# A change to a kernel

A Trainium2 kernel in raw Bass. Each change is traced through the code before it is run; then its result is given, and at the end why.

## The inputs

From the reference program:

~~~python
D_MODEL = 1024
BATCH = 1
SEQ = 1024
DEPTH = 2
GRID_W = 64
CTX_LEN = 256
Q_BLOCK = 128
ROPE_BASE = 10000.0
RMS_EPS = 1e-6
LN_EPS = 1e-5
MLA_HEADS = 8
MLA_Q_LORA = 384
MLA_KV_LORA = 256
MLA_NOPE = 64
MLA_ROPE = 32
MLA_V = 64
MLA_QK = MLA_NOPE + MLA_ROPE
MLA_SCALE = MLA_QK ** -0.5
HEAD_DIM = 64
GQA_HEADS = 8
GQA_KV_HEADS = 2
GQA_GROUP = GQA_HEADS // GQA_KV_HEADS
GQA_SCALE = HEAD_DIM ** -0.5
MIX_WIDTH = MLA_HEADS * MLA_V + GQA_HEADS * HEAD_DIM
IN_SPLITS = (MLA_Q_LORA,
             MLA_Q_LORA + MLA_KV_LORA,
             MLA_Q_LORA + MLA_KV_LORA + MLA_ROPE,
             MLA_Q_LORA + MLA_KV_LORA + MLA_ROPE + GQA_HEADS * HEAD_DIM,
             MLA_Q_LORA + MLA_KV_LORA + MLA_ROPE + (GQA_HEADS + GQA_KV_HEADS) * HEAD_DIM)
IN_COLS = MLA_Q_LORA + MLA_KV_LORA + MLA_ROPE + (GQA_HEADS + 2 * GQA_KV_HEADS) * HEAD_DIM
N_GROUPS = 4
EXPERTS_PER_GROUP = 8
N_EXPERTS = N_GROUPS * EXPERTS_PER_GROUP
TOP_K = 2
D_FF_EXPERT = 512
MOE_BLOCK = 128
def setup_inputs(seed: int = 0) -> dict:
    key = jax.random.key(seed)
    ks = jax.random.split(key, 26)
    f32 = jnp.float32
    L, D = DEPTH, D_MODEL
    def nrm(k, shape, scale):
        return jax.random.normal(k, shape, f32) * scale
    return {
        "x": nrm(ks[0], (BATCH, SEQ, D), 1.0),
        "c": nrm(ks[1], (BATCH, D), 1.0),
        "ctx": nrm(ks[2], (BATCH, CTX_LEN, D), 1.0),
        "c_ctx": nrm(ks[3], (D,), 1.0),
        "w_ada": nrm(ks[4], (L, D, 6 * D), D ** -0.5),
        "b_ada": nrm(ks[5], (L, 6 * D), 0.02),
        "w_in": nrm(ks[6], (L, D, IN_COLS), D ** -0.5),
        "g_q_a": 1.0 + nrm(ks[7], (L, MLA_Q_LORA), 0.02),
        "w_q_b": nrm(ks[8], (L, MLA_Q_LORA, MLA_HEADS * MLA_QK), MLA_Q_LORA ** -0.5),
        "g_kv_a": 1.0 + nrm(ks[9], (L, MLA_KV_LORA), 0.02),
        "w_kv_b": nrm(ks[10], (L, MLA_KV_LORA, MLA_HEADS * (MLA_NOPE + MLA_V)), MLA_KV_LORA ** -0.5),
        "g_gqa_q": 1.0 + nrm(ks[11], (L, HEAD_DIM), 0.02),
        "g_gqa_k": 1.0 + nrm(ks[12], (L, HEAD_DIM), 0.02),
        "w_o": nrm(ks[13], (L, MIX_WIDTH, D), MIX_WIDTH ** -0.5 * BETA),
        "ln1_g": 1.0 + nrm(ks[14], (L, D), 0.02),
        "ln1_b": nrm(ks[15], (L, D), 0.02),
        "w_router_grp": nrm(ks[16], (L, D, N_GROUPS), D ** -0.5),
        "b_router_grp": nrm(ks[17], (L, N_GROUPS), 0.01),
        "w_router_exp": nrm(ks[18], (L, D, N_EXPERTS), D ** -0.5),
        "b_router_exp": nrm(ks[19], (L, N_EXPERTS), 0.01),
        "w_gate": nrm(ks[20], (L, N_EXPERTS, D, D_FF_EXPERT), D ** -0.5),
        "w_up": nrm(ks[21], (L, N_EXPERTS, D, D_FF_EXPERT), D ** -0.5),
        "w_down": nrm(ks[22], (L, N_EXPERTS, D_FF_EXPERT, D), D_FF_EXPERT ** -0.5 * BETA),
        "ln2_g": 1.0 + nrm(ks[23], (L, D), 0.02),
        "ln2_b": nrm(ks[24], (L, D), 0.02),
    }
def setup_inputs(seed=0):
    import zlib
    import numpy as np
    out = dict(_drawn_inputs(seed))
    spreads = {}
    factors = {'ctx': 4.284,
     'g_q_a': 8.0,
     'g_kv_a': 8.0,
     'g_gqa_q': 8.0,
     'g_gqa_k': 8.0,
     'b_router_grp': 8.0,
     'b_router_exp': 6.266}
    for name, (base, spread) in spreads.items():
        noise = np.random.default_rng([zlib.crc32(name.encode()), seed]).standard_normal(out[name].shape)
        drawn = base * np.exp(spread * noise) if base else spread * noise
        out[name] = __import__('jax').numpy.asarray(drawn.astype(out[name].dtype))
    for name, factor in factors.items():
        out[name] = (out[name] * factor).astype(out[name].dtype)
    return out
~~~

## The kernel

This version passes the check below. Parts that the changes do not touch are left out, as marked.

~~~python
import numpy as np
import concourse.bass as bass
from concourse import mybir
from contextlib import ExitStack, contextmanager
F32 = mybir.dt.float32
I32 = mybir.dt.int32
F32R = mybir.dt.float32r
ALU = mybir.AluOpType
ACT = mybir.ActivationFunctionType
AX = mybir.AxisListType
P = 128
D = 1024
# ... lines 13 to 15 left out
KC = D // P
CT = CTX // P
LT = SEQ // P
NT = CT + LT
# ... lines 20 to 23 left out
H_MLA, QLORA, KVLORA, NOPE, ROPE, VD = 8, 384, 256, 64, 32, 64
QK = NOPE + ROPE
# ... lines 26 to 33 left out
Z_ALL = Z_V + H_KV * HD
NGRP, PER, NE, TOPK, FF = 4, 8, 32, 2, 512
# ... lines 36 to 43 left out
        self.eng, self.sem, self.base, self.n = eng, sem, 0, 0
    def start(self, base):
        self.base, self.n = base, 0
# ... lines 47 to 61 left out
def modulation(nc, A, S):
    NW, BUF = 512, 3
    with ExitStack() as cx:
# ... lines 65 to 81 left out
        def _(sp):
            for layer in range(DEPTH):
                w = A["w_ada"][layer].rearrange("(p a) n -> p a n", a=KC)
                with sp.Fori(0, per) as i:
                    for u in range(BUF):
                        if layer:
                            sp.wait_ge(mm_done, (i + layer * per - 1) * BUF + u + 1)
                            sp.dma_start(wt[:, u], w[:, :, bass.ds((i * BUF + u) * NW, NW)]).then_inc(w_full[u], 16)
                        else:
                            sp.wait_ge(mm_done, i * BUF)
                            sp.dma_start(wt[:, u], w[:, :, bass.ds((i * BUF + u) * NW, NW)]).then_inc(w_full[u], 16)
# ... lines 93 to 96 left out
        def _(act):
            act.dma_start(ccol[:, 0, :], A["c_ctx"].rearrange("(p a) -> p a", a=KC)).then_inc(small, 16)
            act.dma_start(ccol[:, 1, :], A["c"][0].rearrange("(p a) -> p a", a=KC)).then_inc(small, 16)
# ... lines 100 to 129 left out
def projections(nc, A, S, C, layer):
    last_layer = layer == DEPTH - 1
    ZW = Z_ALL // 3
    with ExitStack() as cx:
        new_semaphore = cx.enter_context(semaphores(nc))
        def sb(name, shape, dt=F32):
            return cx.enter_context(nc.sbuf_tensor(f"{name}{layer}", shape, dt))
        def sem(name):
            return new_semaphore(f"{name}{layer}")
        w_in = sb("w_in", [P, KC, Z_ALL])
# ... lines 140 to 146 left out
        hT = sb("hT", [P, KC, P])
# ... lines 148 to 152 left out
        qa = sb("qa", [P, 5, P])
        qaT = sb("qaT", [P, 5, P])
        q_tok = sb("q_tok", [P, H_MLA + 1, QK])
        k_tok = sb("k_tok", [P, H_MLA, QK])
# ... lines 157 to 171 left out
        zp = cx.enter_context(nc.psum_tensor(f"zp{layer}", [P, 3, 512], F32))
        up = cx.enter_context(nc.psum_tensor(f"up{layer}", [P, 3, 512], F32))
        w_loaded, x_loaded = sem("w_loaded"), sem("x_loaded")
# ... lines 175 to 183 left out
        PRE, A2, B1 = 8, 5, 16
# ... lines 185 to 187 left out
        def _(sp):
            def load_x(t):
                sp.dma_start(xt[:, :], S["x_s"].rearrange("(t p) n -> t p n", p=P)[bass.ds(t, 1)]
                             .rearrange("a p n -> p (a n)")).then_inc(x_loaded, 16)
            def store(t, ends=0):
                for b in range(2):
                    sp.wait_ge(freed[b], 1 + 6 * t + 6 - ends)
                for n in range(2):
                    sp.dma_start(S["q_mla"][bass.ds(t, 1), n].rearrange("a p h n -> p (a h) n"),
                                 qT[n][:, :, :].bitcast(F32)).then_inc(q_stored, 16)
                    sp.dma_start(S["k_mla"][n, :, :, bass.ds(t * P, P)], kT[n][:, :, :].bitcast(F32)).then_inc(q_stored, 16)
                sp.dma_start(S["q_gqa"][bass.ds(t, 1)].rearrange("a p h n -> p (a h) n"), gqT[:, :, :].bitcast(F32)).then_inc(q_stored, 16)
                sp.dma_start(S["k_gqa"][:, :, bass.ds(t * P, P)], gkT[:, :, :].bitcast(F32)).then_inc(q_stored, 16)
# ... lines 201 to 206 left out
            sp.dma_start(w_in[:, :, :], w).then_inc(w_loaded, 16)
            sp.dma_start(w_q[:, :, :], A["w_q_b"][layer].rearrange("(a p) n -> p a n", p=P)).then_inc(w_loaded, 16)
            sp.dma_start(w_kv[:, :, :], A["w_kv_b"][layer].rearrange("(a p) n -> p a n", p=P)).then_inc(w_loaded, 16)
# ... lines 210 to 219 left out
        def _(pool):
# ... lines 221 to 229 left out
            if layer == 0:
                nc.gpsimd.memset(C["zeros"][:, :], 0.0).then_inc(pool_step, 1)
                pool.wait_ge(pool_step, 1)
                pool.dma_start(S["xb"].rearrange("(b p) n -> p b n", p=P),
                               C["zeros"][:, :].unsqueeze(1).to_broadcast([P, NBP + 1, D])).then_inc(C["xb_zeroed"], 16)
            with pool.Fori(0, NT) as t:
# ... lines 236 to 243 left out
        def _(act):
            def part_a1(t, g):
                act.wait_ge(t_full, g + 1)
                act.wait_ge(z_full, 3 * t)
                for k in range(4):
                    ins = nc.scalar.activation(hT[:, k, :], tp[0][:, k, :], ACT.Identity,
                                               bias=modt[:, bass.ds(t, 1), 0, k:k + 1].rearrange("p a b -> p (a b)"),
                                               scale=modt[:, bass.ds(t, 1), 1, k:k + 1].rearrange("p a b -> p (a b)"))
                ins.then_inc(freed[0], 1)
            def part_a2(t):
                act.wait_ge(z_full, 3 * t + 1)
                nc.scalar.activation(z[:, 0:ZW], zp[:, 0, 0:ZW], ACT.Copy).then_inc(z_act, 1)
                act.wait_ge(z_act, t + 1)
                act.wait_ge(z_out, 2 * t + 1)
                nc.scalar.activation(junk[:, 0:QLORA], z[:, 0:QLORA], ACT.Square, scale=QLORA ** -0.5,
                                     accum_out=ms[:, 0:1]).then_inc(act_step, 1)
                act.wait_ge(act_step, 2 * t + 1)
                nc.scalar.activation(junk[:, 0:KVLORA], z[:, QLORA:Z_KR], ACT.Square, scale=KVLORA ** -0.5,
                                     accum_out=ms[:, 1:2]).then_inc(act_step, 1)
                act.wait_ge(norm_out, t + 1)
                nc.scalar.activation(qa[:, 0:3, :].rearrange("p a n -> p (a n)"), z[:, 0:QLORA], ACT.Copy,
                                     scale=rstd[:, 0:1])
                nc.scalar.activation(qa[:, 3:5, :].rearrange("p a n -> p (a n)"), z[:, QLORA:Z_KR], ACT.Copy,
                                     scale=rstd[:, 1:2]).then_inc(qa_ready, 1)
            def part_b1(t, g):
                act.wait_ge(t_full, g + 3)
                act.wait_ge(up_full, 4 * t)
                nc.scalar.activation(qaT[:, 0:3, :], tp[0][:, 0:3, :], ACT.Copy).then_inc(freed[0], 1)
                for n in range(2):
                    act.wait_ge(up_full, 4 * t + n + 1)
                    nc.scalar.activation(q_tok[:, 4 * n:4 * n + 4, :], up[:, n, 0:4 * QK].rearrange("p (h d) -> p h d", h=4),
                                         ACT.Copy, scale=MLA_SCALE).then_inc(up_act, 1)
                act.wait_ge(up_full, 4 * t + 3)
                kv = up[:, 2, :].rearrange("p (h d) -> p h d", h=4)
                nc.scalar.activation(k_tok[:, 0:4, 0:NOPE], kv[:, :, 0:NOPE], ACT.Copy)
                act.wait_ge(q_stored, 16 * NST * t)
                nc.scalar.activation(v[:, 0:4 * VD].rearrange("p (h d) -> p h d", h=4),
                                     kv[:, :, NOPE:NOPE + VD], ACT.Copy).then_inc(up_act, 1)
                act.wait_ge(dve_step, PRE + A2 + 6 + t * (A2 + B1))
                nc.scalar.activation(gq2[:, :, 0, :], g_tok[:, 0:H_GQA, :], ACT.Copy)
                nc.scalar.activation(gk2[:, 0, :, :, :], g_tok[:, H_GQA:G_ALL, :].unsqueeze(2).to_broadcast([P, H_KV, 2, HD]),
                                     ACT.Copy).then_inc(g_hi, 1)
            def part_b2(t, g):
                act.wait_ge(q_stored, 16 * NST * t)
                for n, dst in enumerate((kT, kT, qT, qT)):
                    act.wait_ge(t_full, g + 5 + n)
                    h0 = 4 * (n % 2)
                    nc.scalar.activation(dst[0][:, h0:h0 + 4, :], tp[n % 2][0:QK, :, :], ACT.Copy).then_inc(hi_done, 1)
                act.wait_ge(t_full, g + 9)
                nc.scalar.activation(gqT[:, 0:4, :], tp[0][:, :, :], ACT.Copy).then_inc(freed[0], 1)
                act.wait_ge(t_full, g + 11)
                nc.scalar.activation(gkT[:, 0:2, :], tp[0][:, 0:2, :], ACT.Copy).then_inc(freed[0], 1)
            act.wait_ge(prep, 128)
            nc.scalar.activation(modt[:, 0:CT], mod[:, 0:1].to_broadcast([P, CT, 2, KC]), ACT.Copy)
# ... lines 298 to 310 stand in the diff
        def _(dve):
            ch = Chain(dve, dve_step)
            def turn(dst, src, heads, half, table, tile):
                w = 4 * half
                cos = table[:, bass.ds(tile, 1), 0, :].to_broadcast([P, heads, w])
                sin = table[:, bass.ds(tile, 1), 1, :].to_broadcast([P, heads, w])
# ... lines 317 to 325 left out
            def part_a1(t, g):
                dve.wait_ge(t_full, g + 2)
                dve.wait_ge(z_full, 3 * t)
                for k in range(4, KC):
                    ins = nc.vector.tensor_scalar(hT[:, k, :], tp[1][:, k - 4, :],
                                                  modt[:, bass.ds(t, 1), 1, k:k + 1].rearrange("p a b -> p (a b)"),
                                                  modt[:, bass.ds(t, 1), 0, k:k + 1].rearrange("p a b -> p (a b)"),
                                                  ALU.mult, ALU.add)
                ins.then_inc(freed[1], 1)
            def part_b1(t, g):
# ... lines 336 to 340 left out
                r = q_tok[:, :, NOPE:QK]
# ... lines 342 to 344 left out
                nc.vector.tensor_copy(k_tok[:, 4:8, 0:NOPE], kv[:, :, 0:NOPE])
# ... lines 346 to 353 left out
                ch.link(nc.vector.tensor_copy(k_tok[:, :, NOPE:QK],
                                              q_tok[:, H_MLA:H_MLA + 1, NOPE:QK].to_broadcast([P, H_MLA, ROPE])))
            def part_a2(t):
                for n in (1, 2):
                    dve.wait_ge(z_full, 3 * t + n + 1)
                    nc.vector.tensor_copy(z[:, n * ZW:(n + 1) * ZW], zp[:, n, 0:ZW]).then_inc(z_out, 1)
                dve.wait_ge(z_out, 2 * t + 2)
                zg = z[:, Z_G:Z_V].rearrange("p (h d) -> p h d", d=HD)
                ch.link(nc.vector.scalar_tensor_tensor(sq[:, :, :], zg, 1.0 / HD, zg, ALU.mult, ALU.mult))
                nc.vector.tensor_reduce(ms[:, 2:2 + G_ALL], sq[:, :, :], AX.X, ALU.add).then_inc(norm_in, 1)
                ch.step(nc.vector.tensor_copy(vg[:, :], z[:, Z_V:Z_ALL]))
                ch.step(nc.vector.tensor_copy(q_tok[:, H_MLA, NOPE:QK], z[:, Z_KR:Z_G]))
                dve.wait_ge(norm_out, t + 1)
                ch.link(nc.vector.tensor_tensor(gn[:, :, :], zg,
                                                rstd[:, 2:2 + G_ALL].unsqueeze(2).to_broadcast([P, G_ALL, HD]), ALU.mult))
                ch.link(nc.vector.tensor_tensor(gn[:, :, :], gn[:, :, :], g_row[:, :, :], ALU.mult))
            def part_b2(t, g):
                dve.wait_ge(q_stored, 16 * NST * t)
                for n, dst in enumerate((kT, kT, qT, qT)):
                    h0 = 4 * (n % 2)
                    dve.wait_ge(hi_done, 4 * t + n + 1)
                    nc.vector.tensor_tensor(dst[1][:, h0:h0 + 4, :], tp[n % 2][0:QK, :, :],
# ... lines 376 to 386 left out
            dve.wait_ge(w_loaded, 48)
            dve.wait_ge(t_loaded, 32)
            for k in range(3):
                ch.step(nc.vector.tensor_scalar(w_q[:, k, :], w_q[:, k, :], g_col[:, k:k + 1], None, ALU.mult))
# ... lines 391 to 410 stand in the diff
        def _(pe):
            ident = C["ident"]
            def bank_free(b, n):
                pe.wait_ge(freed[b], n)
            def part_x(t, taken):
                pe.wait_ge(x_loaded, 16 * (t + 1))
                for b in range(2):
                    bank_free(b, taken)
# ... lines 419 to 446 stand in the diff
                for n in range(2):
                    if n == 0:
# ... lines 449 to 454 left out
                bank_free(1, taken + 1)
                for n, b in ((0, 2), (1, 0)):
                    if n == 1:
                        pe.wait_ge(up_act, 3 * t + 1)
                    for k in range(2):
# ... lines 460 to 486 stand in the diff
            part_heads(NT - 1, taken + 1)
def load_keys_values(nc, S, KV, sp):
# ... lines 489 to 495 left out
def attention(nc, S, C, KV, layer, tiles, kb, name):
# ... lines 497 to 500 left out
    assert GRP[-1][1] == kb
# ... lines 502 to 504 left out
    with ExitStack() as cx:
        new_semaphore = cx.enter_context(semaphores(nc))
        def sb(n, shape, dt=F32):
            return cx.enter_context(nc.sbuf_tensor(f"{n}_{name}{layer}", shape, dt))
        def sem(n):
            return new_semaphore(f"{n}_{name}{layer}")
        qm = [sb(f"qm{n}", [QK, 2, H_MLA, P], F32R) for n in range(2)]
# ... lines 512 to 518 left out
        ot = sb("ot", [P, 2, P])
# ... lines 520 to 533 left out
        def _(sp):
            def q_rows(t, n):
                return S["q_mla"][bass.ds(2 * t + first, 2), n].rearrange("a p h n -> p a h n")
            def body(t):
                if not isinstance(t, int):
                    sp.wait_ge(s_full, STEPS * (t - 1) + 2 * H_MLA)
                for n in range(2):
                    for a in range(2):
                        sp.dma_start(qm[n][:, a].bitcast(F32), S["q_mla"][bass.ds(2 * t + (first + a), 1), n]
                                     .rearrange("a p h n -> p (a h) n")).then_inc(qm_loaded, 16)
                if not isinstance(t, int):
                    sp.wait_ge(s_full, STEPS * t)
                for a in range(2):
                    sp.dma_start(qg[:, a].bitcast(F32), S["q_gqa"][bass.ds(2 * t + (first + a), 1)]
                                 .rearrange("a p h n -> p (a h) n")).then_inc(qg_loaded, 16)
                if isinstance(t, int) and KV["fresh"]:
                    load_keys_values(nc, S, KV, sp)
            body(0)
            if turns > 1:
                with sp.Fori(1, turns) as t:
# ... lines 554 to 634 left out
        def _(act):
# ... lines 636 to 641 left out
            def spread(t, unit):
                act.wait_ge(r_full, UNITS * t + unit + 1)
                act.wait_ge(o_out, UNITS * t + unit)
                nc.scalar.activation(rb[:, :], op[:, 1, :], ACT.Copy).then_inc(r_out, 1)
            with act.Fori(0, turns) as t:
                exponential(t, 0)
                for n in range(STEPS):
# ... lines 649 to 652 left out
                    if NG == 3:
# ... lines 654 to 657 left out
                        nc.scalar.activation(pt[:, unit % 2, lo:hi, hh, a * P:(a + 1) * P], tp[:, 0:hi - lo, :],
                                             ACT.Copy).then_inc(t_act, 1)
# ... lines 660 to 706 left out
        def _(pool):
            with pool.Fori(0, turns) as t:
                for unit in range(UNITS):
                    pool.wait_ge(o_out, UNITS * t + unit + 1)
                    for a in range(2):
                        pool.dma_start(S["o_s"][bass.ds(2 * t + (first + a), 1), :, unit, :].rearrange("a p n -> p (a n)"),
                                       ot[:, a, :]).then_inc(o_stored, 16)
# ... lines 714 to 728 left out
def mix_and_route(nc, A, S, C, LG, layer, stream):
# ... lines 730 to 733 left out
    with ExitStack() as cx:
        new_semaphore = cx.enter_context(semaphores(nc))
        def sb(n, shape):
            return cx.enter_context(nc.sbuf_tensor(f"mr_{n}_{name}", shape, F32))
        def sem(n):
            return new_semaphore(f"mr_{n}_{name}")
        w_o = sb("w_o", [P, KC, D])
        w_r = sb("w_r", [P, KC, NR])
        b_r = sb("b_r", [P, NR])
        bc = sb("bc", [P, 5, D])
        ot = sb("ot", [P, KC, P])
        xt = sb("xt", [P, D])
        oT = sb("oT", [P, KC, P])
# ... lines 747 to 749 left out
        hT = sb("hT", [P, KC, P])
# ... lines 751 to 755 left out
        tp = [cx.enter_context(nc.psum_tensor(f"mr_tp{b}_{name}", [P, 4, P], F32)) for b in range(2)]
        mp = cx.enter_context(nc.psum_tensor(f"mr_mp_{name}", [P, D], F32))
# ... lines 758 to 764 stand in the diff
        block = cx.enter_context(nc.Block())
        STEPS = 9
        def row(ap, t):
            return ap.rearrange("(t p) n -> t p n", p=P)[bass.ds(t + first, 1)].rearrange("a p n -> p (a n)")
        @block.sync
        def _(sp):
            def load(t):
                sp.dma_start(ot[:, :, :], S["o_s"][bass.ds(t + first, 1)].rearrange("a p c n -> p (a c) n")).then_inc(o_loaded, 16)
# ... lines 773 to 780 stand in the diff
            for n, part in enumerate((2, 3, 4)):
                c0 = layer * 6 * D + part * D
# ... lines 783 to 789 left out
            with pool.Fori(0, n_tiles) as t:
                pool_rstd(nc, pool, C, mv, veps, rstd, mv_ready, eps_done, rstd_ready, t)
        @block.scalar
        def _(act):
# ... lines 794 to 800 stand in the diff
            def load_x(t):
                act.dma_start(xt[:, :], row(S["x_s"], t)).then_inc(x_loaded, 16)
# ... lines 803 to 808 left out
            take_o(0)
            with act.Fori(1, n_tiles) as t:
                take_o(t)
# ... lines 812 to 819 left out
        def _(pe):
            def groups(src, t_taken):
                for b in range(2):
                    pe.wait_ge(t_act if b == 0 else t_dve, t_taken)
                    for k in range(4):
# ... lines 825 to 833 stand in the diff
                        ins = nc.tensor.matmul(mp[:, n * 512:(n + 1) * 512], oT[:, k, :], w_o[:, k, n * 512:(n + 1) * 512],
                                               start=(k == 0), stop=(k == KC - 1))
                    ins.then_inc(mix_full, 1)
            def route(t, taken):
                pe.wait_ge(h_ready, t + 1)
                groups(h, taken)
                pe.wait_ge(t_act, taken + 1)
                pe.wait_ge(t_dve, taken + 1)
                for k in range(KC):
                    ins = nc.tensor.matmul(rp[:, 0:NR], hT[:, k, :], w_r[:, k, :], start=(k == 0), stop=(k == KC - 1))
                ins.then_inc(r_full, 1)
            pe.wait_ge(w_loaded, 16)
# ... lines 846 to 848 left out
            with pe.Fori(1, n_tiles) as t:
                mix(t)
                route(t - 1, t - 1)
            route(n_tiles - 1, n_tiles - 1)
# ... lines 853 to 862 stand in the diff
            def norm(t):
                ch.start(1 + STEPS * t)
                for n in range(2):
                    dve.wait_ge(mix_full, 2 * t + n + 1)
# ... lines 867 to 869 left out
                dve.wait_ge(x_loaded, 16 * (t + 1))
# ... lines 871 to 880 left out
                assert ch.n == STEPS - 1
                nc.vector.tensor_tensor(h[:, :], h[:, :], bc[:, 1, :], ALU.add).then_inc(h_ready, 1)
            def logits(t):
                dve.wait_ge(r_full, t + 1)
                ch.step(nc.vector.tensor_tensor(LG[:, bass.ds(t + first, 1), :].rearrange("p a n -> p (a n)"), rp[:, 0:NR],
# ... lines 886 to 895 stand in the diff
                norm(t)
            take_h(n_tiles - 1)
            ch.start(STEPS * n_tiles)
            logits(n_tiles - 1)
def routing(nc, S, C, R, layer):
    t0 = 0 if layer < DEPTH - 1 else CT
    nt = NT - t0
    nb = n_blocks(nt)
    MAXB = nt
    with ExitStack() as cx:
        new_semaphore = cx.enter_context(semaphores(nc))
        def sb(n, shape, dt=F32):
            return cx.enter_context(nc.sbuf_tensor(f"rt_{n}{layer}", shape, dt))
        def sem(n):
            return new_semaphore(f"rt_{n}{layer}")
        T = {k: sb(f"t_{k}", list(C["dram"][k].shape)) for k in ("rev", "edges", "block_no", "upto")}
# ... lines 912 to 921 left out
        oh = [sb(f"oh{k}", [P, nt, PER]) for k in range(TOPK)]
        sel = sb("sel", [P, nt, NGRP, PER])
        leg = sb("leg", [P, nt, PER])
        E = [sb(f"E{k}", [P, nt, NGRP, PER]) for k in range(TOPK)]
# ... lines 926 to 942 left out
        def _(sp):
            for k, tile in T.items():
                sp.dma_start(tile[(slice(None),) * len(tile.shape)], C["dram"][k]).then_inc(tables, 16)
# ... lines 946 to 963 left out
        def _(dve):
# ... lines 965 to 1014 left out
            for k in range(TOPK):
# ... lines 1016 to 1026 left out
        def _(pool):
            pool.wait_ge(h_loaded, 16)
            for k in range(TOPK):
                pool.wait_ge(idx_ready, k + 1)
                for t in range(nt):
                    pool.indirect_dma_start(S["xb"][:, :], bass.IndirectOffsetOnAxis(R["idx"][:, k, t:t + 1], 0),
                                            h[:, t, :], None, bounds_check=S["xb"].shape[0] - 1).then_inc(scattered, 16)
            pool.wait_ge(scattered, 16 * TOPK * nt)
def experts(nc, A, S, C, R, layer):
    nb = n_blocks(NT if layer < DEPTH - 1 else LT)
    turns = (nb + 1) // 2
    FC = FF // P
    with ExitStack() as cx:
        new_semaphore = cx.enter_context(semaphores(nc))
        def sb(n, shape):
            return cx.enter_context(nc.sbuf_tensor(f"ex_{n}{layer}", shape, F32))
        def sem(n):
            return new_semaphore(f"ex_{n}{layer}")
        wg = sb("wg", [P, 2, KC, FF])
        wu = sb("wu", [P, 2, KC, FF])
        wd = sb("wd", [P, 2, FC, D])
        xb = sb("xb", [P, 2, D])
        xT = sb("xT", [P, KC, P])
        sg = sb("sg", [P, FF])
        hm = sb("hm", [P, FF])
        hT = sb("hT", [P, FC, P])
# ... lines 1053 to 1055 left out
        gp = cx.enter_context(nc.psum_tensor(f"ex_gp{layer}", [P, FF], F32))
        vp = cx.enter_context(nc.psum_tensor(f"ex_vp{layer}", [P, FF], F32))
        yp = cx.enter_context(nc.psum_tensor(f"ex_yp{layer}", [P, D], F32))
# ... lines 1059 to 1065 stand in the diff
            return eng.value_load(R["blk"][0:1, 0:1], min_val=1, max_val=nb)
        @block.sync
        def _(sp):
            n = filled(sp)
            with sp.Fori(0, turns) as i:
                for u in range(2):
# ... lines 1072 to 1081 stand in the diff
        @block.gpsimd
        def _(pool):
            n = filled(pool)
            rows = S["xb"].rearrange("(b p) n -> b p n", p=P)
            pool.dma_start(xb[:, 0, :], rows[0]).then_inc(x_loaded[0], 16)
            with pool.Fori(0, turns) as i:
                for u in range(2):
                    b = 2 * i + u
                    with pool.If(b < n):
                        pool.wait_ge(x_turned, 2 * b)
                        pool.dma_start(xb[:, 1 - u, :], rows[bass.ds(b + 1, 1)].rearrange("a p n -> p (a n)")).then_inc(x_loaded[1 - u], 16)
                        pool.wait_ge(y_act, b + 1)
                        pool.wait_ge(y_dve, b + 1)
                        pool.dma_start(rows[bass.ds(b, 1)].rearrange("a p n -> p (a n)"), y[:, :]).then_inc(y_stored, 16)
            pool.wait_ge(y_stored, n * 16)
        @block.tensor
        def _(pe):
            def turn_x(u, loads, b):
                pe.wait_ge(x_loaded[u], 16 * loads)
                for k in range(2):
                    pe.wait_ge(xT_act if k == 0 else xT_dve, b)
                    for c in range(4):
                        ins = nc.tensor.transpose(tx[k][:, c, :], xb[:, u, bass.ts(4 * k + c, P)], C["ident"][:, :])
# ... lines 1105 to 1107 left out
            with pe.Fori(0, turns) as i:
                for u in range(2):
                    b = 2 * i + u
                    with pe.If(b < n):
# ... lines 1112 to 1115 left out
                        for k in range(KC):
                            ins = nc.tensor.matmul(gp[:, :], xT[:, k, :], wg[:, u, k, :], start=(k == 0), stop=(k == KC - 1))
# ... lines 1118 to 1120 left out
                        for k in range(KC):
                            ins = nc.tensor.matmul(vp[:, :], xT[:, k, :], wu[:, u, k, :], start=(k == 0), stop=(k == KC - 1))
# ... lines 1123 to 1125 left out
                        pe.wait_ge(hT_ready, b)
                        for c in range(FC):
                            ins = nc.tensor.transpose(th[:, c, :], hm[:, bass.ts(c, P)], C["ident"][:, :])
                        ins.then_inc(h_turned, 1)
                        pe.wait_ge(hT_ready, b + 1)
                        pe.wait_ge(d_loaded[u], 16 * (i + 1))
                        pe.wait_ge(y_act, b)
                        pe.wait_ge(y_dve, b)
                        for m in range(2):
# ... lines 1135 to 1141 stand in the diff
                act.wait_ge(x_turned, 2 * b + 1)
                nc.scalar.activation(xT[:, 0:4, :], tx[0][:, :, :], ACT.Copy).then_inc(xT_act, 1)
            n = filled(act)
            take_x(0)
            with act.Fori(0, turns) as i:
                for u in range(2):
                    b = 2 * i + u
                    with act.If(b < n):
                        act.wait_ge(g_full, b + 1)
# ... lines 1151 to 1157 stand in the diff
        def _(dve):
            def take_x(b):
                dve.wait_ge(x_turned, 2 * b + 2)
# ... lines 1161 to 1163 left out
            with dve.Fori(0, turns) as i:
                for u in range(2):
                    b = 2 * i + u
                    with dve.If(b < n):
                        dve.wait_ge(u_full, b + 1)
                        dve.wait_ge(silu_done, b + 1)
                        dve.wait_ge(h_turned, b)
                        nc.vector.tensor_tensor(hm[:, :], sg[:, :], vp[:, :], ALU.mult).then_inc(hm_ready, 1)
# ... lines 1172 to 1178 stand in the diff
    last = layer == DEPTH - 1
    t0 = CT if last else 0
    nt = NT - t0
    with ExitStack() as cx:
        new_semaphore = cx.enter_context(semaphores(nc))
        def sb(n, shape):
            return cx.enter_context(nc.sbuf_tensor(f"cb_{n}{layer}", shape, F32))
        def sem(n):
            return new_semaphore(f"cb_{n}{layer}")
        y = [sb(f"y{k}", [P, nt, D]) for k in range(TOPK)]
# ... lines 1189 to 1192 left out
        stats = sb("stats", [P, 2, 6])
        mv = sb("mv", [P, 2])
# ... lines 1195 to 1201 stand in the diff
        STEPS = 7
        @block.gpsimd
        def _(pool):
            for t in range(nt):
# ... lines 1206 to 1213 stand in the diff
            c0 = layer * 6 * D + 5 * D
            sp.dma_start(bc[:, 0, :], S["ada"][0, c0:c0 + D].partition_broadcast(P)).then_inc(w_loaded, 16)
            sp.dma_start(bc[:, 1, :], S["ada"][1, c0:c0 + D].partition_broadcast(P)).then_inc(w_loaded, 16)
            sp.dma_start(bc[:, 2, :], A["ln2_g"][layer].partition_broadcast(P)).then_inc(w_loaded, 16)
            sp.dma_start(bc[:, 3, :], A["ln2_b"][layer].partition_broadcast(P)).then_inc(w_loaded, 16)
            xs = S["x_s"].rearrange("(t p) n -> t p n", p=P)
            dst = (out[0] if last else S["x_s"]).rearrange("(t p) n -> t p n", p=P)
            with sp.Fori(0, nt) as t:
                sp.wait_ge(x_used, t)
                sp.dma_start(xt[:, :], xs[bass.ds(t + t0, 1)].rearrange("a p n -> p (a n)")).then_inc(x_loaded, 16)
                sp.wait_ge(x2_ready, t + 1)
                sp.dma_start(dst[bass.ds(t, 1)].rearrange("a p n -> p (a n)"), x2[:, :]).then_inc(out_stored, 16)
            sp.wait_ge(out_stored, 16 * nt)
        @block.vector
# ... lines 1228 to 1240 stand in the diff
                    ya, yc = (y[k][:, bass.ds(t, 1), :].rearrange("p a n -> p (a n)") for k in range(TOPK))
                    ch.link(nc.vector.tensor_scalar(u[:, :], ya, w[0], None, ALU.mult))
                    ch.link(nc.vector.scalar_tensor_tensor(u[:, :], yc, w[1], u[:, :], ALU.mult, ALU.add))
                    ch.link(nc.vector.tensor_tensor(u[:, :], u[:, :], bc[:, gate, :], ALU.mult))
                    dve.wait_ge(x_loaded, 16 * (t + 1))
# ... lines 1246 to 1254 left out
                    assert ch.n == STEPS
CONSTS = ("ident", "tri", "ones", "mhalf", "eps")
def backbone(nc, A, consts, out, stop=None):
    S = {}
    def dram(name, shape):
        S[name] = nc.dram_tensor(name, shape, F32, kind="Internal").ap()
    dram("x_s", [NT * P, D])
    dram("h_s", [NT * P, D])
    dram("o_s", [NT, P, KC, P])
    dram("ada", [2, DEPTH * 6 * D])
    dram("q_mla", [NT, 2, QK, H_MLA, P])
    dram("q_gqa", [NT, P, H_GQA, P])
    dram("k_mla", [2, QK, H_MLA, NT * P])
    dram("k_gqa", [P, 2 * H_KV, NT * P])
    dram("v_s", [NT * P, (H_MLA + H_KV) * VD])
    dram("xb", [(NBP + 1) * P, D])
    with ExitStack() as cx:
        C = {k: cx.enter_context(nc.sbuf_tensor(f"c_{k}", list(consts[k].shape), F32)) for k in CONSTS}
        C["dram"] = consts
        C["xb_zeroed"] = cx.enter_context(nc.semaphore("xb_zeroed"))
        R = {"lg": cx.enter_context(nc.sbuf_tensor("logits", [P, NT, NGRP + NE], F32)),
             "wt": cx.enter_context(nc.sbuf_tensor("weights", [P, TOPK, NT], F32)),
             "idx": cx.enter_context(nc.sbuf_tensor("slots", [P, TOPK, NT], I32)),
             "blk": cx.enter_context(nc.sbuf_tensor("blocks", [P, NB + 3], I32))}
        loaded = cx.enter_context(nc.semaphore("consts_loaded"))
        with nc.Block() as block:
            @block.sync
            def _(sp):
                for k in CONSTS:
                    n = len(consts[k].shape)
# ... lines 1285 to 1290 left out
        for layer in range(DEPTH):
# ... lines 1292 to 1296 left out
            with ExitStack() as kx:
                new_semaphore = kx.enter_context(semaphores(nc))
                KV = {"k_mla": [kx.enter_context(nc.sbuf_tensor(f"k_mla{n}_{layer}", [QK, H_MLA, NT * P], F32R)) for n in range(2)],
                      "k_gqa": kx.enter_context(nc.sbuf_tensor(f"k_gqa{layer}", [P, 2 * H_KV, NT * P], F32R)),
                      "v": kx.enter_context(nc.sbuf_tensor(f"v_all{layer}", [P, NT, (H_MLA + H_KV) * VD], F32)),
# ... lines 1302 to 1370 left out
~~~

## The check

Each version is built for the chip and then run in the instruction-level simulator with its race detector on. The run must end, and the outputs must be finite and agree with the reference within bounds. A version can fail by a data race, a semaphore race, a deadlock, NaN or inf, wrong values, a read of memory that it has not written, or a refusal by the build. The simulator fills memory that was never written with NaN and refuses most reads of bytes that still belong to an earlier tile.

## Change 1, to the kernel above

~~~diff
--- before.py
+++ after.py
@@ -298,13 +298,13 @@
             nc.scalar.activation(modt[:, CT:NT], mod[:, 1:2].to_broadcast([P, LT, 2, KC]), ACT.Copy).then_inc(modt_ready, 1)
             act.wait_ge(dve_step, PRE)
             part_a1(0, 0)
-            part_a2(0)
             with act.Fori(1, NT) as t:
                 g = 2 + TG * (t - 1)
                 part_a1(t, g)
+                part_a2(t - 1)
                 part_b1(t - 1, g)
-                part_a2(t)
                 part_b2(t - 1, g)
+            part_a2(NT - 1)
             part_b1(NT - 1, 2 + TG * (NT - 1) - 2)
             part_b2(NT - 1, 2 + TG * (NT - 1) - 2)
         @block.vector
@@ -391,20 +391,18 @@
             for k in range(2):
                 ch.step(nc.vector.tensor_scalar(w_kv[:, k, :], w_kv[:, k, :], g_col[:, 3 + k:4 + k], None, ALU.mult))
             assert ch.n == PRE
-            ch.start(PRE)
             part_a1(0, 0)
-            part_a2(0)
-            assert ch.n == A2
             with dve.Fori(1, NT) as t:
                 g = 2 + TG * (t - 1)
-                ch.start((t - 1) * (A2 + B1) + (PRE + A2))
+                ch.start((t - 1) * (A2 + B1) + PRE)
                 part_a1(t, g)
+                part_a2(t - 1)
+                assert ch.n == A2
                 part_b1(t - 1, g)
-                assert ch.n == B1
-                part_a2(t)
                 assert ch.n == A2 + B1
                 part_b2(t - 1, g)
-            ch.start(PRE + A2 + (NT - 1) * (A2 + B1))
+            ch.start(PRE + (NT - 1) * (A2 + B1))
+            part_a2(NT - 1)
             part_b1(NT - 1, 2 + TG * (NT - 1) - 2)
             part_b2(NT - 1, 2 + TG * (NT - 1) - 2)
         @block.tensor
@@ -419,28 +417,32 @@
                     for k in range(4):
                         ins = nc.tensor.transpose(tp[b][:, k, :], xt[:, bass.ts(4 * b + k, P)], ident[:, :])
                     ins.then_inc(t_full, 1)
-            def groups(t, jobs, taken):
+            def groups(jobs, taken, between=None):
                 for n, job in enumerate(jobs):
                     b = n % 2
                     bank_free(b, taken + n // 2)
                     for k, (src, rows) in enumerate(job):
                         ins = nc.tensor.transpose(tp[b][0:rows, k, :], src, ident[:, :])
                     ins.then_inc(t_full, 1)
-            def part_z(t, taken):
-                bank_free(0, taken + 1)
-                bank_free(1, taken + 1)
-                for n in range(3):
+                    if between:
+                        between(n)
+            def part_z(t, n, taken=None, chunks=range(KC)):
+                if taken is not None:
+                    bank_free(0, taken + 1)
+                    bank_free(1, taken + 1)
+                if 0 in chunks:
                     if n == 0:
                         pe.wait_ge(z_act, t)
                     else:
                         pe.wait_ge(z_out, 2 * t)
-                    for k in range(KC):
-                        ins = nc.tensor.matmul(zp[:, n, 0:ZW], hT[:, k, :], w_in[:, k, n * ZW:(n + 1) * ZW],
-                                               start=(k == 0), stop=(k == KC - 1))
+                for k in chunks:
+                    ins = nc.tensor.matmul(zp[:, n, 0:ZW], hT[:, k, :], w_in[:, k, n * ZW:(n + 1) * ZW],
+                                           start=(k == 0), stop=(k == KC - 1))
+                if KC - 1 in chunks:
                     ins.then_inc(z_full, 1)
             def part_b1(t, taken):
                 pe.wait_ge(qa_ready, t + 1)
-                groups(t, [[(qa[:, k, :], P) for k in range(3)], [(qa[:, k, :], P) for k in (3, 4)]], taken)
+                groups([[(qa[:, k, :], P) for k in range(3)], [(qa[:, k, :], P) for k in (3, 4)]], taken)
             def part_up(t, taken):
                 bank_free(0, taken + 1)
                 HW = 4 * QK
@@ -460,27 +462,29 @@
                         ins = nc.tensor.matmul(up[:, b, :], qaT[:, 3 + k, :], w_kv[:, k, n * 512:(n + 1) * 512],
                                                start=(k == 0), stop=(k == 1))
                     ins.then_inc(up_full, 1)
-            def part_heads(t, taken):
+            def part_heads(t, taken, between=None):
                 pe.wait_ge(dve_step, PRE + A2 + B1 + t * (A2 + B1))
                 pe.wait_ge(up_act, 3 * t + 3)
                 pe.wait_ge(up_dve, t + 1)
                 gg = gq2[:, :, :, :].bitcast(F32).rearrange("p h a d -> p (h a d)")
                 kk = gk2[:, :, :, :, :].bitcast(F32).rearrange("p a h b d -> p (a h b d)")
-                groups(t, [[(k_tok[:, h, :], QK) for h in range(4)], [(k_tok[:, h, :], QK) for h in range(4, 8)],
+                groups([[(k_tok[:, h, :], QK) for h in range(4)], [(k_tok[:, h, :], QK) for h in range(4, 8)],
                            [(q_tok[:, h, :], QK) for h in range(4)], [(q_tok[:, h, :], QK) for h in range(4, 8)],
                            [(gg[:, bass.ts(j, P)], P) for j in range(4)], [(gg[:, bass.ts(j, P)], P) for j in range(4, 8)],
-                           [(kk[:, bass.ts(j, P)], P) for j in range(2)], [(kk[:, bass.ts(j, P)], P) for j in range(2, 4)]], taken)
+                           [(kk[:, bass.ts(j, P)], P) for j in range(2)], [(kk[:, bass.ts(j, P)], P) for j in range(2, 4)]], taken, between)
             pe.wait_ge(dve_step, PRE)
             pe.wait_ge(w_loaded, 48)
             part_x(0, 0)
-            part_z(0, 0)
+            for n in range(3):
+                part_z(0, n, 0 if n == 0 else None)
             with pe.Fori(1, NT) as t:
                 taken = 1 + 6 * (t - 1)
                 part_x(t, taken)
+                part_z(t, 0, taken)
                 part_b1(t - 1, taken + 1)
                 part_up(t - 1, taken + 1)
-                part_z(t, taken)
-                part_heads(t - 1, taken + 2)
+                part_z(t, 1)
+                part_heads(t - 1, taken + 2, lambda k: part_z(t, 2, chunks=[k]))
             taken = 1 + 6 * (NT - 1)
             part_b1(NT - 1, taken)
             part_up(NT - 1, taken)
@@ -758,7 +762,7 @@
         rp = cx.enter_context(nc.psum_tensor(f"mr_rp_{name}", [P, 512], F32))
         w_loaded, v_loaded, o_loaded, x_loaded = sem("w_loaded"), sem("v_loaded"), sem("o_loaded"), sem("x_loaded")
         t_full, t_act, t_dve = sem("t_full"), sem("t_act"), sem("t_dve")
-        o_taken = [sem("o_taken_act"), sem("o_taken_dve")]
+        o_taken = sem("o_taken")
         mix_full, r_full, steps = sem("mix_full"), sem("r_full"), sem("steps")
         mv_ready, eps_done, rstd_ready = sem("mv_ready"), sem("eps_done"), sem("rstd_ready")
         x1_ready, h_ready, out_stored = sem("x1_ready"), sem("h_ready"), sem("out_stored")
@@ -773,8 +777,7 @@
             load(0)
             sp.dma_start(w_o[:, :, :], A["w_o"][layer].rearrange("(a p) n -> p a n", p=P)).then_inc(w_loaded, 16)
             with sp.Fori(1, n_tiles) as t:
-                for e in o_taken:
-                    sp.wait_ge(e, t)
+                sp.wait_ge(o_taken, t)
                 load(t)
         @block.gpsimd
         def _(pool):
@@ -794,7 +797,7 @@
             def take_o(t):
                 act.wait_ge(o_loaded, 16 * (t + 1))
                 act.wait_ge(mix_full, 2 * t)
-                nc.scalar.activation(oT[:, 0:4, :], ot[:, 0:4, :], ACT.Copy).then_inc(o_taken[0], 1)
+                nc.scalar.activation(oT[:, :, :], ot[:, :, :], ACT.Copy).then_inc(o_taken, 1)
             def take_h(t):
                 act.wait_ge(t_full, 2 * t + 1)
                 nc.scalar.activation(hT[:, 0:4, :], tp[0][:, :, :], ACT.Copy).then_inc(t_act, 1)
@@ -825,9 +828,8 @@
                         ins = nc.tensor.transpose(tp[b][:, k, :], src[:, bass.ts(4 * b + k, P)], C["ident"][:, :])
                     ins.then_inc(t_full, 1)
             def mix(t):
-                for e in o_taken:
-                    pe.wait_ge(e, t + 1)
-                if not isinstance(t, int):
+                pe.wait_ge(o_taken, t + 1)
+                if not (isinstance(t, int) and t == 0):
                     pe.wait_ge(steps, STEPS * (t - 1) + 3)
                 for n in range(2):
                     for k in range(KC):
@@ -853,10 +855,6 @@
         @block.vector
         def _(dve):
             ch = Chain(dve, steps)
-            def take_o(t):
-                dve.wait_ge(o_loaded, 16 * (t + 1))
-                dve.wait_ge(mix_full, 2 * t)
-                nc.vector.tensor_copy(oT[:, 4:8, :], ot[:, 4:8, :]).then_inc(o_taken[1], 1)
             def take_h(t):
                 dve.wait_ge(t_full, 2 * t + 2)
                 nc.vector.tensor_copy(hT[:, 4:8, :], tp[1][:, :, :]).then_inc(t_dve, 1)
@@ -886,10 +884,8 @@
                                                 b_r[:, :], ALU.add))
             dve.wait_ge(v_loaded, 144)
             ch.link(nc.vector.tensor_scalar(bc[:, 2, :], bc[:, 2, :], 1.0, None, ALU.add))
-            take_o(0)
             norm(0)
             with dve.Fori(1, n_tiles) as t:
-                take_o(t)
                 take_h(t - 1)
                 ch.start(STEPS * t)
                 logits(t - 1)
@@ -1059,7 +1055,7 @@
         g_loaded, u_loaded, d_loaded, x_loaded = ([sem(f"{n}_loaded{u}") for u in range(2)] for n in "gudx")
         x_turned, xT_act, xT_dve = sem("x_turned"), sem("xT_act"), sem("xT_dve")
         g_full, u_full, silu_done, hm_ready = sem("g_full"), sem("u_full"), sem("silu_done"), sem("hm_ready")
-        h_turned, hT_ready, y_full = sem("h_turned"), sem("hT_ready"), sem("y_full")
+        h_turned, hT_ready, y_full = sem("h_turned"), sem("hT_ready"), [sem("y_full0"), sem("y_full1")]
         y_act, y_dve, y_stored = sem("y_act"), sem("y_dve"), sem("y_stored")
         block = cx.enter_context(nc.Block())
         def filled(eng):
@@ -1072,10 +1068,8 @@
                     b = 2 * i + u
                     with sp.If(b < n):
                         e = sp.value_load(R["blk"][0:1, bass.ds(b + 1, 1)], min_val=0, max_val=NE - 1)
-                        sp.wait_ge(y_full, 2 * i)
                         w = [A[k][layer][bass.ds(e, 1)].rearrange("e (a p) n -> p (e a) n", p=P) for k in ("w_gate", "w_up", "w_down")]
-                        if u:
-                            sp.wait_ge(y_full, 2 * i)
+                        sp.wait_ge(y_full[u], i)
                         sp.dma_start(wg[:, u], w[0]).then_inc(g_loaded[u], 16)
                         sp.dma_start(wu[:, u], w[1]).then_inc(u_loaded[u], 16)
                         sp.dma_start(wd[:, u], w[2]).then_inc(d_loaded[u], 16)
@@ -1135,7 +1129,7 @@
                             for c in range(FC):
                                 ins = nc.tensor.matmul(yp[:, m * 512:(m + 1) * 512], hT[:, c, :], wd[:, u, c, m * 512:(m + 1) * 512],
                                                        start=(c == 0), stop=(c == FC - 1))
-                        ins.then_inc(y_full, 1)
+                        ins.then_inc(y_full[u], 1)
         @block.scalar
         def _(act):
             def take_x(b):
@@ -1151,7 +1145,7 @@
                         act.wait_ge(hm_ready, b)
                         nc.scalar.activation(sg[:, :], gp[:, :], ACT.Silu).then_inc(silu_done, 1)
                         take_x(b + 1)
-                        act.wait_ge(y_full, b + 1)
+                        act.wait_ge(y_full[u], i + 1)
                         act.wait_ge(y_stored, 16 * b)
                         nc.scalar.activation(y[:, 0:512], yp[:, 0:512], ACT.Copy).then_inc(y_act, 1)
         @block.vector
@@ -1172,7 +1166,7 @@
                         take_x(b + 1)
                         dve.wait_ge(h_turned, b + 1)
                         nc.vector.tensor_copy(hT[:, :, :], th[:, :, :]).then_inc(hT_ready, 1)
-                        dve.wait_ge(y_full, b + 1)
+                        dve.wait_ge(y_full[u], i + 1)
                         dve.wait_ge(y_stored, 16 * b)
                         nc.vector.tensor_copy(y[:, 512:D], yp[:, 512:D]).then_inc(y_dve, 1)
 def combine(nc, A, S, C, R, layer, out):
@@ -1195,7 +1189,7 @@
         veps = sb("veps", [P, 1])
         rstd = sb("rstd", [P, 1])
         filler = sb("filler", [P, 1])
-        gathered, w_loaded, x_loaded = sem("gathered"), sem("w_loaded"), sem("x_loaded")
+        gathered, w_loaded, x_loaded = [sem(f"gathered{t}") for t in range(nt)], sem("w_loaded"), sem("x_loaded")
         steps, mv_ready, eps_done, rstd_ready = sem("steps"), sem("mv_ready"), sem("eps_done"), sem("rstd_ready")
         x_used, x2_ready, out_stored = sem("x_used"), sem("x2_ready"), sem("out_stored")
         block = cx.enter_context(nc.Block())
@@ -1206,8 +1200,8 @@
                 for k in range(TOPK):
                     pool.indirect_dma_start(y[k][:, t, :], None, S["xb"][:, :],
                                             bass.IndirectOffsetOnAxis(R["idx"][:, k, t:t + 1], 0),
-                                            bounds_check=S["xb"].shape[0] - 1).then_inc(gathered, 16)
-            with pool.Fori(0, nt) as t:
+                                            bounds_check=S["xb"].shape[0] - 1).then_inc(gathered[t], 16)
+            for t in range(nt):
                 pool_rstd(nc, pool, C, mv, veps, rstd, mv_ready, eps_done, rstd_ready, t)
         @block.sync
         def _(sp):
@@ -1228,13 +1222,13 @@
         def _(dve):
             ch = Chain(dve, steps)
             dve.wait_ge(w_loaded, 64)
-            dve.wait_ge(gathered, 16 * TOPK * nt)
             for gate, first, n in ((0, 0, CT), (1, CT, LT)):
                 if last and gate == 0:
                     continue
                 done = 0 if last else first
-                with dve.Fori(0, n) as i:
+                for i in range(n):
                     t = i + done
+                    dve.wait_ge(gathered[t], 16 * TOPK)
                     ch.start((i + done) * STEPS)
                     dve.wait_ge(x2_ready, t)
                     w = [R["wt"][:, k, bass.ds(t, 1)] for k in range(TOPK)]
~~~

### Trace

1. Hunks in order.
 - Projections, ScalarE: `part_a2` moves from tile t to tile t-1, before `part_b1(t - 1, g)`. It touches z, zp bank 0, junk, ms, qa, `z_act`, `act_step`, `qa_ready`.
 - Projections, VectorE: the same shift, with new `ch.start` bases. It touches z, zp banks 1 and 2, sq, ms, vg, q_tok row 8, gn, `dve_step`.
 - Projections, TensorE: `groups` gains `between`; `part_z` splits by bank and by chunk; the call order changes.
 - mix_and_route: `o_taken` becomes one semaphore, ScalarE copies all of oT, VectorE's `take_o` goes, and the int test in `mix` changes.
 - experts: `y_full` becomes a pair indexed by u; SP's waits shrink to one.
 - combine: `gathered` becomes nt semaphores; the Pool and VectorE loops become Python loops.

2. Chain counts. `part_a2` has link, step, step, link, link, so 5 = A2. The VectorE sequence of chained parts was a2(0), b1(0), a2(1), b1(1), and it stays so. At t=1 the base is 8, a2(0) ends at 13 and b1(0) ends at 29. ScalarE waits for 8+5+6=19 and TensorE for 8+5+16=29. At t=5 the base is 92 and b1(4) ends at 113; the wait is 29+4*21=113. The tail base is 8+9*21=197 and b1(9) ends at 218, as TensorE's 29+189 expects. The first `start(PRE)` is removed, but `part_a1` links nothing. The counts agree.

3. `t_full` and `freed`. `part_z` increments neither. Per loop trip `t_full` still gets 2 for x, 2 for qa and 8 for heads. At t=1, g=2: x gives 3 and 4, qa gives 5 and 6, heads give 7 to 14. Consumers still increment `freed` in the order a1, b1, b2. `part_z(t, 0, taken)` waits for taken+1, which a1(t) supplies, and `part_b1` asks for the same value. Unchanged.

4. Can the new order deadlock? Trip 1: TensorE does x(1), and both a1(1) wait for `z_full` 3, given by the prologue. TensorE's z(1,0) waits for `z_act` 1, the first act of ScalarE's a2(0), which needs `z_full` 1. VectorE's a2(0) needs `z_full` 2 and 3, present. The statistics go through the pool, then `qa_ready` reaches 1, which `part_b1(0)` needs. z(1,1) needs `z_out` 2, given by a2(0). In heads(0), z(1,2) asks for the same 2. None of b1(0), b2(0) waits for `z_full`. Trip 5 repeats this: a1(5) needs 15, and trip 4 ended with z(4,2) bringing 15. The tail, a2(9), needs 28 to 30, all issued in trip 9. No cycle.

5. Does the interleaved accumulation break? heads has 8 jobs, so `between(n)` runs for n=0..7 and KC=8. Chunk 0 has `start`, chunk 7 has `stop` and the `z_full` increment. The transposes between go to the tp tensors, while zp bank 2 is a separate 2 KiB bank. The Trainium skill's PSUM page says a first matmul clears bits only in the bank it writes, on the quadrants it writes. So a transpose in tp leaves the sum in zp bank 2 intact. ScalarE and VectorE read only tp meanwhile; VectorE read zp bank 2 earlier, before `z_out` 2t.

6. hT lifetime. z(t,2) now reads hT late, in heads(t-1). The next writers are both a1(t+1), each behind `z_full` 3t+3, the increment on chunk 7. Matmuls complete in program order, as the skill's TensorE page states, so all earlier reads are finished.

7. z lifetime. ZW = 1440/3 = 480. ScalarE reads z[480:640]; VectorE overwrites it at tile t+1. VectorE waits for `z_full` 3(t+1)+2, and z(t+1,1) is issued after `part_b1(t)` waited for `qa_ready` t+1, carried by the last ScalarE copy. That orders it. z[0:480] is written and read by ScalarE alone. Its read of 480:640 follows `z_out` 2t+1.

8. qa, ms, rstd, q_tok, vg. ScalarE writes qa at a2(t), after b1(t-1), which waited for `up_full` 4(t-1)+3; that matmul follows both qa transpose groups. ms is rewritten only after the engine waited for the previous `norm_out`. q_tok row 8 is not among heads h 0..7 that TensorE reads. vg's consumer is in left-out lines; the former order a2(t) before b2(t-1) and the present one both put a2(t) after b1(t-1), with only b2(t-1) and a1(t+1) now in front. No printed reader is newly exposed.

9. gq2, gk2 and k_tok are rewritten by b1(t). Both engines pass a1(t+1) first, whose `t_full` wait lies beyond the last heads group of t-1. Still closed.

10. mix. ot has one reader now; SP waits for `o_taken` t before load t. ScalarE waits for `o_loaded` 16(t+1) and `mix_full` 2t, then writes all eight chunks of oT; TensorE waits for t+1. The removed VectorE block held waits on `o_loaded` and `mix_full` 2t; norm(t-1) had already waited for `mix_full` 2t. Does `take_h(t-1)` overwrite hT early? logits(t-2) waited for `r_full` t-1, so no. In the int test, t=0 skips as before, and loop values wait for 9(t-1)+3 as before.

11. experts. Slot u at turn i last served block 2(i-1)+u; that block's final matmul makes `y_full[u]` = i. SP waits for exactly i. At i=0 this is 0, at i=1 it is 1. TensorE finished all three weight reads before it. ScalarE and VectorE wait for i+1, the count after block 2i+u. Blocks past n are skipped on every engine alike, always at the end. The separate load semaphores per u leave one load per semaphore in flight.

12. combine. Each `gathered[t]` receives two increments of 16, and VectorE waits for 32, the full total; the skill's DMA page says only the full count means data landed. Non-last layer: t = 0,1 then 2..9, ten semaphores. Last layer: t = 0..7, eight. Names with layer appended are distinct ("00".."90", "01".."71"). Slices `y[k][:, t, :]` of later gathers are other bytes than those read. `bass.ds` with an int is used elsewhere (`part_a1(0, 0)`). The Chain base (i+done)*7 is an int and unchanged in value. At most ten semaphores replace one, small beside the 256 on the core, of which some are reserved.

13. Weighing. No fault was found. The riskiest new access is the late read of hT by z(t,2) between the head transposes, closed by `act.wait_ge(z_full, 3 * t)` and VectorE's twin. Residual risk is in left-out lines: SP's loop, the head of VectorE's `part_b1`, and `pool_rstd` with an int. The forecast is that the version passes.

Verdict before the run: it passes the check (chance of passing: 90 in 100).

### Result

The version passed the check.

## Why change 1 passed

A near version failed with a data race:

~~~text
PsumBankConflict: PSUM bank conflict (core 0): PE WRITE(mr_mp_ctx0) and the earlier DVE READ(mr_mp_ctx0) both use PSUM bank 2, partitions 0-31, and nothing orders them: the earlier instruction is DVE instruction #1212 and engine PE is only synchronized with DVE instructions through #1211.
Prior Instruction I-4955 : DVE TensorTensor wait:S[mr_mix_full_ctx0]>=1 out=[dt.float32@mr_u_ctx0_set:[[1024, 128], [1, 512]]] in=[dt.float32@mr_mp_ctx0_set:[[1024, 128], [1, 512]], dt.float32@mr_bc_ctx0_set:[[5120, 128], [1, 512]]] op=AluOpType.mult  update:S[mr_steps_ctx0]++1
[cut]
~~~

From that version to this one:

~~~diff
--- before.py
+++ after.py
@@ -830,5 +830,5 @@
             def mix(t):
                 pe.wait_ge(o_taken, t + 1)
-                if not isinstance(t, int):
+                if not (isinstance(t, int) and t == 0):
                     pe.wait_ge(steps, STEPS * (t - 1) + 3)
                 for n in range(2):
~~~

The weak place is bank reuse in `mix`. Before the change, VectorE ran `take_o(t)` after `norm(t - 1)`, and TensorE waited for both `o_taken` semaphores to reach t + 1. VectorE's increment therefore also reported that it had passed its reads of `mp`. Now only ScalarE increments `o_taken`, which says nothing about those reads.

What remains is `pe.wait_ge(steps, STEPS * (t - 1) + 3)`. At t = 1 it asks for 3: one link on `bc[:, 2, :]`, then the two multiplies that read the halves of `mp`.

The near version skips this wait for every Python int. Its message shows a PE write to `mr_mp_ctx0` that is not ordered after DVE #1212, the TensorTensor on `mr_mix_full_ctx0` >= 1 that updates `mr_steps_ctx0`. The context stream has two tiles, so `pe.Fori(1, n_tiles)` makes one trip. Likely that trip hands `mix` the plain int 1. The new test skips only t == 0, so the wait is present either way.

The deciding rule comes from the message: two engines on one PSUM bank and the same partitions must be ordered. The skill's PSUM page says the same by bank and quadrant.

On a chip. No chip run of this version is shown, and a pass in the simulator leaves that open.

The trace in hindsight. The forecast was right. Step 10 came nearest to deciding it, but it closed the risk too lightly.

- Step 10 is false in "loop values wait for 9(t-1)+3 as before". With the old test, t = 1 in ctx0 skipped the wait, as the near run implies; the new test waits for 3. The step also missed that the removed `o_taken[1]` increment ordered the reads of `mp`.
- Step 9 is false in "Both engines pass a1(t+1) first". For t = 9 there is no a1(10). On ScalarE, b1(9) waits for `t_full` 108 + 3 = 111, past the 110 reached after heads(8).

Step 13 rested on left-out lines: SP's loop, the head of VectorE's `part_b1` and `pool_rstd`. The pass settles these in the simulator.

To carry over. When an engine's share of a copy is removed, list what its semaphore increment also ordered, here the earlier reads of a PSUM bank. Check that the remaining wait runs on every reuse, including a one-trip loop whose index may be a plain int.
